# A change to a kernel

A Trainium2 kernel in raw Bass. Each change is traced through the code before it is run; then its result is given, and at the end why.

## The inputs

From the reference program:

~~~python
D_MODEL = 1024
BATCH = 1
SEQ = 2048
DEPTH = 1
DEC_BATCH = 1
DEC_SEQ = 64
PAST_LEN = 1024
CHUNK = 64
D_MIX = D_MODEL
D_CONV = D_MIX // 2
CONV_GROUPS = 8
CONV_W = 3
D_GLA = D_MIX - D_CONV
N_HEADS = 4
HEAD_V = D_GLA // N_HEADS
HEAD_K = HEAD_V // 2
D_QK = N_HEADS * HEAD_K
GATE_RANK = 16
GATE_TAU = 16.0
D_FF = 2816
FFN_CONV_W = 3
EPS = 1e-6
D_IN_PROJ = 3 * D_CONV + 2 * D_QK + D_GLA + GATE_RANK + D_GLA
SPLITS = list(np.cumsum([D_CONV, D_CONV, D_CONV, D_QK, D_QK, D_GLA, GATE_RANK])[:].tolist())
kernel_name = "hybrid_conv_gla_streaming_encoder_step"
_drawn_inputs = setup_inputs
def setup_inputs(seed: int = 0) -> dict:
    key = jax.random.key(seed)
    ks = jax.random.split(key, 20)
    f32 = jnp.float32
    nrm = lambda k, s, sc: jax.random.normal(k, s, f32) * sc
    return {
        "x_prompt": nrm(ks[0], (BATCH, SEQ, D_MODEL), 1.0),
        "x_sample": nrm(ks[1], (DEC_BATCH, DEC_SEQ, D_MODEL), 1.0),
        "state_conv": nrm(ks[2], (DEPTH, DEC_BATCH, CONV_W - 1, D_CONV), 1.0),
        "state_gla": nrm(ks[3], (DEPTH, DEC_BATCH, N_HEADS, HEAD_K, HEAD_V), 1.0),
        "state_ffn_conv": nrm(ks[4], (DEPTH, DEC_BATCH, FFN_CONV_W - 1, 2 * D_FF), 1.0),
        "w_in": nrm(ks[5], (DEPTH, D_MODEL, D_IN_PROJ), D_MODEL ** -0.5),
        "w_alpha": nrm(ks[6], (DEPTH, GATE_RANK, D_QK), GATE_RANK ** -0.5),
        "b_alpha": nrm(ks[7], (DEPTH, D_QK), 0.01),
        "conv_w": nrm(ks[8], (DEPTH, CONV_W, D_CONV), CONV_W ** -0.5),
        "g_conv": 1.0 + nrm(ks[9], (DEPTH, D_CONV), 0.02),
        "g_gla": 1.0 + nrm(ks[10], (DEPTH, HEAD_V), 0.02),
        "w_out": nrm(ks[11], (DEPTH, D_MIX, D_MODEL), D_MIX ** -0.5),
        "norm1": 1.0 + nrm(ks[12], (DEPTH, D_MODEL), 0.02),
        "norm2": 1.0 + nrm(ks[13], (DEPTH, D_MODEL), 0.02),
        "w_up": nrm(ks[14], (DEPTH, D_MODEL, 2 * D_FF), D_MODEL ** -0.5),
        "ffn_conv_w": nrm(ks[15], (DEPTH, FFN_CONV_W, 2 * D_FF), FFN_CONV_W ** -0.5),
        "w_down": nrm(ks[16], (DEPTH, D_FF, D_MODEL), D_FF ** -0.5),
        "final_norm": 1.0 + nrm(ks[17], (D_MODEL,), 0.02),
    }
def setup_inputs(seed=0):
    import zlib
    import numpy as np
    out = dict(_drawn_inputs(seed))
    spreads = {}
    factors = {'b_alpha': 8.0, 'g_conv': 4.526, 'g_gla': 6.947, 'norm2': 2.73, 'final_norm': 2.863}
    for name, (base, spread) in spreads.items():
        noise = np.random.default_rng([zlib.crc32(name.encode()), seed]).standard_normal(out[name].shape)
        drawn = base * np.exp(spread * noise) if base else spread * noise
        out[name] = __import__('jax').numpy.asarray(drawn.astype(out[name].dtype))
    for name, factor in factors.items():
        out[name] = (out[name] * factor).astype(out[name].dtype)
    return out
~~~

## The kernel

This version passes the check below. Parts that the changes do not touch are left out, as marked.

~~~python
from contextlib import ExitStack
import concourse.bass as bass
from concourse import mybir
F32 = mybir.dt.float32
F32R = mybir.dt.float32r
U32 = mybir.dt.uint32
ACT = mybir.ActivationFunctionType
ALU = mybir.AluOpType
P = 128
D = 1024
KT = D // P
SEQ = 2048
DEC = 64
D_CONV = 512
CJ = D_CONV // P
HEADS = 4
HK = 64
HV = 128
RANK = 16
TAU = 16.0
D_FF = 2816
NF = D_FF // P
# ... lines 23 to 27 left out
C_V = C_K + HEADS * HK
C_GR = C_V + HEADS * HV
C_R = C_GR + RANK
NB = 3
# ... lines 32 to 34 left out
TILES = [6, 6, 5]
NCOL = [768, 768, 580]
HALF = [384, 384, 290]
CHUNKS = [[(0, h), (h, h)] for h in HALF]
Z_CHUNKS = [[(0, 256), (256, 512)], [(0, 256), (256, 512)], [(0, 256), (256, 324)]]
WMAX = 768
CMAX = 384
# ... lines 42 to 44 left out
PIECES = [{2: [(0, 128)], 4: [(128, 128)], 6: [(256, 128)]},
# ... lines 46 to 55 left out
NP = 7
# ... lines 57 to 62 stand in the diff
LAST_HEAD_SHARE = [0, 0, 0, 2, 2, 2, 2]
# ... lines 64 to 70 left out
    return next(c for c, (c0, n) in enumerate(CHUNKS[b]) if col < c0 + n)
# ... lines 72 to 74 left out
    c0, n = chunk
# ... lines 76 to 78 left out
def is_last(f):
    return isinstance(f, int) and f == NF - 1
# ... lines 81 to 95 left out
def wait(eng, sem, value):
    if isinstance(value, int) and value <= 0:
        return
    eng.wait_ge(sem, value)
def build(nc, x_prompt, x_sample, state_conv, state_gla, state_ffn, w_in, w_alpha, b_alpha, conv_w,
          g_conv, g_gla, w_out, norm1, norm2, w_up, ffn_conv_w, w_down, final_norm,
          y_prompt, y_sample, conv_prompt, gla_prompt, ffn_prompt, conv_sample, gla_sample, ffn_sample):
    with ExitStack() as ctx:
        def sem(name):
            return ctx.enter_context(nc.semaphore(name))
        def place(name, at, shape, dt=F32):
            size = 4
            for n in shape[1:]:
                size *= n
            return nc.alloc_sbuf_tensor_at(name, shape, dt, offset=at), -(-(at + size) // 32) * 32
        at = -(-nc.sbuf_base // 32) * 32
        gain, at = place("gain", at, [P, D])
        ident, at = place("ident", at, [P, P])
        params, at = place("params", at, [P, 12, 2 * NF])
        ffn_half, at = place("ffn_half", at, [P, 2, 2, 2 * NF])
        ffn_tail, at = place("ffn_tail", at, [P, 2, 2 * NF])
        ffn_tail_s, at = place("ffn_tail_s", at, [P, 2, 2 * NF])
        conv_tail, at = place("conv_tail", at, [P, 2, CJ])
        conv_tail_s, at = place("conv_tail_s", at, [P, 2, CJ])
        eps_t, at = place("eps_t", at, [P, 1])
        ssq, at = place("ssq", at, [P, 8])
        msq, at = place("msq", at, [P, 8])
        rstd, at = place("rstd", at, [P, 8])
        decay, at = place("decay", at, [P, 2, 2])
# ... lines 125 to 134 stand in the diff
        raw, at = place("raw", at, [P, SLOTS, D])
        gla_y_at = at
        gla_y, at = place("gla_y", gla_y_at, [P, HEADS, WMAX])
        conv_y, at = place("conv_y", at, [P, CJ, WMAX])
        raw_gr, _ = place("raw_gr", at - 4 * KT * RANK, [P, KT, RANK])
        rows, _ = place("rows", gla_y_at, [2 * NF, 12, P])
        xs_b, _ = place("xs_b", gla_y_at + 16 * WMAX, [P, 4, WMAX])
        xs_last, _ = place("xs_last", gla_y_at, [P, 4, WMAX])
        xo, x_end = place("xo", x_at, [P, NP, 2, 4 * CMAX], F32R)
        xo_raw, _ = place("xo_raw", x_at, [P, NP, 2, 4 * CMAX])
# ... lines 145 to 147 left out
        resid, then = place("resid", at, [P, max(TILES), D])
# ... lines 149 to 151 left out
        at = then
        a_at = at
        conv_u, at = place("conv_u", a_at, [P, 2 + WMAX])
        rs_conv, _ = place("rs_conv", a_at, [P, WMAX])
        squares, at = place("squares", a_at, [P, D])
        t_at = at
        gate_in, at = place("gate_in", t_at, [2 * RANK, WMAX])
        lg, at = place("lg", at, [P, 2 * P])
        soft, at = place("soft", at, [P, 2 * P])
        b_cum, at = place("b_cum", at, [P, 2, P])
        q_exp, at = place("q_exp", at, [P, 2, 2, P])
        k_exp, at = place("k_exp", at, [P, 2, P])
        k_end, at = place("k_end", at, [P, 2, P])
        k_end_t, at = place("k_end_t", at, [P, HEADS, 2, HK])
        att, at = place("att", at, [P, HEADS, P])
        o_sq, t_end = place("o_sq", at, [P, HEADS, P])
        x_in, at = place("x_in", t_at, [P, NX, D])
        conv_sq, _ = place("conv_sq", at, [P, CJ, CMAX])
        x_n, at = place("x_n", at, [P, 2, D])
        at = max(at, t_end)
        tst, at = place("tst", at, [P, 4, 4, CMAX])
        tri, at = place("tri", at, [P, P])
        ones, at = place("ones", at, [P, P])
        gla_s, at = place("gla_s", at, [P, 2, HV])
        gla_s_smp, at = place("gla_s_smp", at, [P, 2, HV])
        w_al, at = place("w_al", at, [2 * RANK, 2 * P])
        w_gr, at = place("w_gr", at, [P, KT, 2 * RANK], F32R)
        b_al, a_end = place("b_al", at, [P, 2 * P])
        up_u, at = place("up_u", a_at, [P, 2, 2 + WMAX])
        up_y, at = place("up_y", at, [P, 2, WMAX])
        y_n, at = place("y_n", at, [P, 2, D])
        wd_raw, at = place("wd_raw", at, [P, D])
        wd_hi, at = place("wd_hi", at, [P, 2, D], F32R)
        wd_lo, at = place("wd_lo", at, [P, 2, D], F32R)
        hid_hi, at = place("hid_hi", at, [P, 2, WMAX], F32R)
        hid_lo, at = place("hid_lo", at, [P, 2, WMAX], F32R)
        tails_out, _ = place("tails_out", a_at, [2 * NF, 8, P])
        assert at <= a_end
        wu_raw, at = place("wu_raw", a_end, [P, 4, 512])
        wu_sum, at = place("wu_sum", at, [P, 4, 512])
        gain_2, _ = place("gain_2", at - 4 * D, [P, D])
        xs_a, _ = place("xs_a", a_end, [P, 4, WMAX])
        squares_2, _ = place("squares_2", x_at, [P, D])
# ... lines 195 to 201 stand in the diff
        lo_ready = [sem(f"lo_ready{s}") for s in range(SLOTS)]
        rows_zero, rows_ready, consts_ready, small_ready = sem("rows_zero"), sem("rows_ready"), sem("consts_ready"), sem("small_ready")
        rows_turned, params_ready = sem("rows_turned"), sem("params_ready")
        gain_ready, gain_2_ready = sem("gain_ready"), sem("gain_2_ready")
        gr_loaded, gr_high, gr_ready = sem("gr_loaded"), sem("gr_high"), sem("gr_ready")
        stored = [sem("stored0"), sem("stored1")]
        states_stored = sem("states_stored")
        tails_turned, tails_ready = sem("tails_turned"), sem("tails_ready")
        mid_stored, ops_stored, sums_stored = sem("mid_stored"), sem("ops_stored"), sem("sums_stored")
        gap_zero, x_sums = sem("gap_zero"), sem("x_sums")
# ... lines 212 to 214 left out
            def wait(self, eng, name, value):
                if self.base[name] + value > 0:
                    eng.wait_ge(self.sems[name], self.base[name] + value)
# ... lines 218 to 223 left out
                        "turned": 2 * tiles, "hi": 2 * tiles, "lo": 2 * tiles}
# ... lines 225 to 260 left out
        mix_sems = {name: sem(f"mix_{name}") for name in mix_counts(0)}
        first = [Norm(b, 0) for b in range(NB)]
        second = [Norm(b, 1) for b in range(NB)]
        final = [Norm(b, 2) for b in range(NB)]
        mixes = [Counts(mix_sems, {name: sum(mix_counts(blk)[name] for blk in range(b)) for name in mix_sems})
                 for b in range(NB)]
        up_done = sem("up_done")
        r1_read, c11_read = sem("r1_read"), sem("c11_read")
# ... lines 269 to 276 stand in the diff
        xo_high, xo_low_v, xo_low_p = sem("xo_high"), sem("xo_low_v"), sem("xo_low_p")
        resid_ready = [sem("resid_ready0"), sem("resid_ready1")]
        DOWN_BEFORE = [sum(2 * TILES[blk] * NF for blk in range(b)) for b in range(NB)]
# ... lines 280 to 301 left out
        def units(b):
            def v_unit(slot):
                src = w_in[0, 2 * slot * P:2 * (slot + 1) * P, C_V:C_V + HEADS * HV].rearrange("(k p) c -> p k c", p=P)
# ... lines 305 to 326 left out
        def load_unit(sp, unit):
            src, s, n = unit
# ... lines 329 to 333 left out
        def high_unit(act, unit, used=None):
            _, s, n = unit
# ... lines 336 to 339 left out
        def low_unit(pool, unit):
            _, s, n = unit
# ... lines 342 to 346 left out
        def mix_events(b):
            groups = [(j, m, c) for j in range(CJ) for m in range(3) for c in range(len(CHUNKS[b]))]
            steps = [(s, t) for t in range(TILES[b]) for s in ("XYZ" if tile_cols(b, t)[1] == P else "XZ")]
# ... lines 350 to 359 left out
        def low_part(eng, n, c0, w):
            return eng.tensor_tensor(xt_lo[:, HEADS + n, c0:c0 + w], gla_y[:, n, c0:c0 + w],
                                     xt_hi[:, HEADS + n, c0:c0 + w].bitcast(F32), ALU.subtract)
        def down_before(b, f):
            return DOWN_BEFORE[b] + f * (2 * TILES[b])
        def before(b, f, n):
# ... lines 366 to 371 stand in the diff
            return sum((TILES[blk] + 1 - t % 2) // 2 for blk in range(b)) + t // 2
        def tap_cols(b):
            return BTS[b] if b < NB - 1 else BTS[b] + GAP + DEC
        def wu_source(i):
            tile, n = (wu_raw, A_RAW[i]) if i in A_RAW else (wu_sum, A_SUM[i])
            return tile[:, n, :]
        def up_load(b, f):
            return [w_up_v[:, :, bass.ds(m * D_FF + f * P, P)] for m in range(2)]
# ... lines 380 to 385 left out
        def _(sp):
            def load_gain(src):
                sp.dma_start(gain[:, :], src.partition_broadcast(P)).then_inc(gain_ready, 16)
            def load_parameters():
                sp.wait_ge(rows_zero, 1)
                with nc.allow_non_contiguous_dma(reason="small parameters"):
# ... lines 392 to 397 left out
                    sp.dma_start(rows[0:CJ, G_CONV, :], g_conv[0].rearrange("(f p) -> f p", p=P)).then_inc(rows_ready, 16)
# ... lines 399 to 413 stand in the diff
            def store_result(b, t):
                final[b].wait(sp, "scaled", t + 1)
                m = tile_cols(b, t)[1]
                sp.dma_start(y_rows(b, t), y_n[0:m, t % 2, :]).then_inc(stored[t % 2], 16)
            for b in range(NB):
                mix, n1, n2 = mixes[b], first[b], second[b]
                prep = units(b)
                nt, c = TILES[b], HALF[b]
                def load_x(i, blk):
                    t = FIRST_ORDER[blk][i]
                    m = tile_cols(blk, t)[1]
                    sp.dma_start(x_in[0:m, i % NX, :], x_rows(blk, t)).then_inc(first_sems[f"loaded{i % NX}"], 16)
# ... lines 426 to 428 left out
                for t in range(0 if b else nt):
                    n1.wait(sp, "scaled", t - NX + 1)
# ... lines 431 to 495 left out
                for j, t in enumerate(LAST_ORDER[b]):
                    if b + 1 < NB and NX + j < TILES[b + 1]:
                        first[b + 1].wait(sp, "scaled", j + 1)
# ... lines 499 to 502 left out
                if b == NB - 1:
                    mix.wait(sp, "out_done", 8 * nt)
                    n2.wait(sp, "squared", nt)
                    for i in range(3, 5):
                        load_x_op(0, i)
# ... lines 508 to 553 stand in the diff
                    store_result(b - 1, t)
                    if t < TILES[b]:
                        load_resid(b, t)
            for b in range(NB):
                last = b == NB - 1
# ... lines 559 to 566 stand in the diff
                    sp.wait_ge(tails_ready, 2)
# ... lines 568 to 575 left out
            for par in range(2):
                sp.wait_ge(stored[par], 16 * sum((nt + 1 - par) // 2 for nt in TILES))
        @block.gpsimd
        def _(pool):
# ... lines 580 to 593 left out
            for b in range(NB):
                mix, n1, n2 = mixes[b], first[b], second[b]
# ... lines 596 to 631 left out
                for n in range(CJ):
                    mix.wait(pool, "y_hi", len(head_parts(b)) + n + 1)
                    mix.inc(pool.tensor_tensor(xt_lo[:, n, 0:ncol], conv_y[:, n, 0:ncol],
                                               xt_hi[:, n, 0:ncol].bitcast(F32), ALU.subtract), "y_lo")
# ... lines 636 to 638 left out
                if b == NB - 1:
                    mix.wait(pool, "y_lo", HEADS - 2 + CJ)
                    mix.wait(pool, "y_lo_first", 2 * nch)
# ... lines 642 to 652 stand in the diff
                pool.wait_ge(xo_high, NP * b + i + 1)
                v = [t[:, XO_AT[i], n, :].rearrange("p (k c) -> p k c", k=4)[:, :, 0:c] for t, n in ((xo, 1), (xo_raw, 1), (xo, 0))]
                for k in range(4):
                    last = pool.tensor_tensor(v[0][:, k], v[1][:, k], v[2][:, k].bitcast(F32), ALU.subtract)
                last.then_inc(xo_low_p, 1)
            def low_hidden(b, f, par):
# ... lines 659 to 667 left out
            def low_down(g, par):
                pool.wait_ge(wd_high, g + 1)
                for r in (slice(0, 512), slice(512, 1024)):
                    last = pool.tensor_tensor(wd_lo[:, par, r], wd_raw[:, r], wd_hi[:, par, r].bitcast(F32), ALU.subtract)
                last.then_inc(wd_low, 1)
# ... lines 673 to 699 stand in the diff
            for b in range(NB):
                last = b == NB - 1
                ffn_step(b, 0, 0)
                ffn_step(b, 1, 1)
                ffn_loop(pool, lambda f, d: ffn_step(b, f, d))
                ffn_step(b, NF - 2, 0)
# ... lines 706 to 708 left out
        def _(act):
# ... lines 710 to 716 left out
            def norm_copy(norm, i, b, t, halves):
                c0, m = tile_cols(b, t)
                for h in range(2):
                    norm.wait(act, "turned", 2 * i + h + 1)
# ... lines 721 to 723 left out
            def first_rstd(b, i):
                m = tile_cols(b, FIRST_ORDER[b][i])[1]
                first[b].wait(act, "scaled", i - 1 if b == 0 else 0)
                first[b].wait(act, f"loaded{i % NX}", 16 * (i // NX + 1))
                norm_rstd(first[b], i, m, x_in[0:m, i % NX, :], squares[0:m, :])
            def first_high(b, i):
# ... lines 730 to 742 stand in the diff
                v = [t[:, XO_AT[i], n, :].rearrange("p (k c) -> p k c", k=4)[:, :, 0:c] for t, n in ((xo, 0), (xo_raw, 1))]
                act.activation(v[0], v[1], ACT.Copy).then_inc(xo_high, 1)
# ... lines 745 to 751 left out
            def earlier_rows(b, m, f):
# ... lines 753 to 755 left out
                if b == NB - 1:
                    n = 2 + BTS[b]
                    act.activation(up_u[:, m, n:n + GAP], at_column(params[:, FFN_PREV:FFN_PREV + 2], col), ACT.Copy).then_inc(gap_rows, 1)
# ... lines 759 to 773 left out
            def high_hidden(b, f, par):
                g = b * NF + f
                act.wait_ge(gated, g + 1)
                prev = before(b, f, 1)
                if prev:
                    wait(act, down_done, down_before(*prev))
                n = BTS[b]
# ... lines 781 to 786 stand in the diff
                final[b].wait(act, "scaled", t - 1)
# ... lines 788 to 790 left out
            for b in range(NB):
                mix, n1, n2 = mixes[b], first[b], second[b]
# ... lines 793 to 796 left out
                def read_group(g):
# ... lines 798 to 800 left out
                    src = ps[:, g % 4, 0:w]
# ... lines 802 to 900 left out
                for ev in mix_events(b):
                    if ev[0] == "G":
                        _, j, m, c = ev
# ... lines 904 to 916 left out
                    more = t + 1 < nt
# ... lines 918 to 962 left out
                for j in range(nt + 2):
                    if j < nt:
                        m = tile_cols(b, order[j])[1]
                        n2.wait(act, "scaled", j - 1)
# ... lines 967 to 970 left out
                    if j == nt and nxt:
                        for i in (3, 4):
                            for u in units(nxt)["norm1", i]:
                                high_unit(act, u, (mix, "out_done", 8 * nt))
                    if j >= 2:
                        norm_copy(n2, j - 2, b, order[j - 2], (stash(b, 0), stash(b, 1)))
                    if nxt and NX <= j + 2 < TILES[nxt]:
# ... lines 978 to 1013 stand in the diff
                    high_x(b, 4)
                if edge == 1 and b:
                    act.preload_act_table_set("natural_log_exp_and_others")
# ... lines 1017 to 1027 stand in the diff
                earlier_rows(b, 0, f)
# ... lines 1029 to 1044 stand in the diff
                    for t in range(4, TILES[b - 1]):
                        final_rstd(b - 1, t)
                    act.preload_act_table(ACT.Silu)
                if edge == NF - 1 and b + 1 < NB:
# ... lines 1049 to 1052 left out
                act.wait_ge(c21_read, g + 1)
                wait(act, gated, g)
# ... lines 1055 to 1061 stand in the diff
                if edge == 0 and b:
                    act.preload_act_table_set("natural_log_exp_and_others")
# ... lines 1064 to 1080 left out
        def _(pe):
# ... lines 1082 to 1108 left out
            for b in range(NB):
                mix, n1, n2 = mixes[b], first[b], second[b]
# ... lines 1111 to 1227 left out
                for ev in mix_events(b):
                    if ev[0] == "G":
                        _, j, m, c = ev
# ... lines 1231 to 1240 left out
                    more = t + 1 < nt
# ... lines 1242 to 1284 left out
            def up_product(b, par, i):
# ... lines 1286 to 1292 stand in the diff
                nt = TILES[b]
                for n in share:
                    t, h = n // 2, n % 2
                    c0, m = tile_cols(b, t)
                    bank = 4 + (par * 2 * nt + n) % 4
                    pe.wait_ge(bank_free, down_before(b, f) + n + 1)
# ... lines 1299 to 1305 left out
                    last.then_inc(down_done, 1)
            def down_ready(b, f):
                g = b * NF + f
                pe.wait_ge(h_lo, g + 1)
                pe.wait_ge(wd_low, g + 1)
            def ffn_step(b, f, par):
                g = b * NF + f
                edge = f if isinstance(f, int) else None
                prev, prev2 = before(b, f, 1), before(b, f, 2)
                tails = tail_shares(*prev2) if prev2 else None
# ... lines 1316 to 1322 stand in the diff
                        else:
                            pe.wait_ge(xo_low_p, len(LOW_BY_P) * b + LOW_BY_P.index(i) + 1)
                    if i == 0:
                        wait(pe, c11_read, g - 1)
                    if i == 1:
                        wait(pe, c21_read, g)
                    if i == 2:
                        pe.wait_ge(r1_read, g + 1)
                    if i == 3:
                        pe.wait_ge(r2_read, g + 1)
                    if i == 4:
                        wait(pe, c12_read, g)
                    if i == 5:
                        pe.wait_ge(r3_read, g + 1)
                    if i == 6:
                        pe.wait_ge(c22_read, g + 1)
                    up_product(b, par, i).then_inc(up_done, 1)
                    if edge == 0 and b == 0 and i < 2:
                        turn_2(NB - 1, TILES[NB - 1] - 2 + i)
                    if prev2:
                        down(*prev2, par, tails[i])
                    if prev and heads[i]:
                        if not ready:
                            down_ready(*prev)
                        ready = True
                        down(*prev, 1 - par, heads[i])
# ... lines 1349 to 1364 left out
            for i in range(8):
                src = (ffn_tail, ffn_tail_s, conv_tail, conv_tail_s)[i // 2]
# ... lines 1367 to 1372 left out
        def _(dve):
# ... lines 1374 to 1381 left out
            def first_low(b, i):
                c0, m = tile_cols(b, FIRST_ORDER[b][i])
                norm = first[b]
                for h in range(2):
                    norm.wait(dve, "hi", 2 * i + h + 1)
# ... lines 1387 to 1390 left out
            def low_x(b, i):
                c = HALF[b]
                dve.wait_ge(xo_high, NP * b + i + 1)
                v = [t[:, XO_AT[i], n, :].rearrange("p (k c) -> p k c", k=4)[:, :, 0:c] for t, n in ((xo, 1), (xo_raw, 1), (xo, 0))]
                dve.tensor_tensor(v[0], v[1], v[2].bitcast(F32), ALU.subtract).then_inc(xo_low_v, 1)
            def sum_up(g, part):
# ... lines 1397 to 1405 stand in the diff
                else:
                    dve.tensor_tensor(s3, a0, g0, ALU.subtract).then_inc(wu_summed, 1)
                    dve.wait_ge(wu_summed, 4 * g + 2)
                    dve.tensor_tensor(s4, a1, s2, ALU.subtract).then_inc(wu_summed, 1)
            for b in range(NB):
                mix, n1, n2 = mixes[b], first[b], second[b]
# ... lines 1412 to 1482 left out
                for ev in mix_events(b):
                    if ev[0] == "G":
                        _, j, m, c = ev
# ... lines 1486 to 1489 left out
                        src = ps[:, gi % 3, 0:w]
# ... lines 1491 to 1520 left out
                    more = t + 1 < nt
# ... lines 1522 to 1541 left out
                def add_out(p, t):
                    m = tile_cols(b, t)[1]
                    for h in range(2):
                        s = slice(h * 512, (h + 1) * 512)
                        mix.wait(dve, "out_done", n_out + h + 1)
                        prev = x_in[0:m, 1 + t % 2, s] if p == 0 else resid[0:m, t, s]
                        mix.inc(dve.tensor_tensor(resid[0:m, t, s], ps[0:m, (n_out + h) % 4, :], prev, ALU.add), "out_read")
                    return n_out + 2
                for p in range(3):
                    for t in range(nt):
# ... lines 1552 to 1562 left out
                                                      ALU.add), "csum")
# ... lines 1564 to 1570 stand in the diff
                    t1, t2, t3, n4 = (tst[:, n, :, c0:c0 + w] for n in range(4))
                    dve.tensor_tensor(t1, c, a, ALU.subtract).then_inc(x_sums, 1)
                    dve.tensor_tensor(t3, d, c, ALU.subtract).then_inc(x_sums, 1)
                    dve.wait_ge(x_sums, done + 1)
                    dve.tensor_tensor(t2, d, t1, ALU.subtract).then_inc(x_sums, 1)
                    dve.wait_ge(x_sums, done + 3)
                    dve.tensor_tensor(n4, bb, t2, ALU.subtract).then_inc(x_sums, 1)
                    return done + 4
                order = LAST_ORDER[b]
                dve.wait_ge(gain_2_ready, 16)
                wait(dve, sums_stored, 16 * 4 * b)
# ... lines 1582 to 1588 left out
                for j in range(nt + 3):
# ... lines 1590 to 1595 left out
                    if b == NB - 1 and j == 1:
                        sum_up(0, 0)
                    if b == NB - 1 and j == 4:
                        low_x(0, 1)
                    if 1 <= j <= nt:
# ... lines 1601 to 1615 stand in the diff
                    t, h = n // 2, n % 2
                    m = tile_cols(b, t)[1]
                    s = slice(h * 512, (h + 1) * 512)
                    dve.wait_ge(down_done, down_before(b, f) + (n + 1))
                    bank = 4 + (par * 2 * nt + n) % 4
# ... lines 1621 to 1646 left out
            def put(b, m, bank, part, done):
                h = HALF[b]
                if b < NB - 1:
                    last = dve.tensor_tensor(up_u[:, m, 2 + h:2 + 2 * h], ps[:, bank, 0:h], part[:, 0:h], ALU.add)
                else:
                    n, s = BTS[b] - h, BTS[b] - h + GAP
                    dve.tensor_tensor(up_u[:, m, 2 + h:2 + h + n], ps[:, bank, 0:n], part[:, 0:n], ALU.add)
# ... lines 1654 to 1661 stand in the diff
                edge = f if isinstance(f, int) else None
                prev, prev2 = before(b, f, 1), before(b, f, 2)
                tails = tail_shares(*prev2) if prev2 else None
                heads = head_shares(*prev) if prev else None
                at_last = edge == NF - 1 and b + 1 < NB
                def adds(i):
                    if prev2:
                        add_down(*prev2, par, tails[i])
                    if prev:
                        add_down(*prev, 1 - par, heads[i])
                if prev:
                    finish_up(*prev)
                if edge == 0 and b:
                    low_x(b, 3)
                adds(0)
# ... lines 1677 to 1682 stand in the diff
                adds(1)
                if b == 0 and not is_last(f):
                    sum_up(g + 1, 0)
                    sum_up(g + 1, 1)
                adds(2)
                dve.wait_ge(up_done, NP * g + 4)
                dve.tensor_tensor(r_3[:, 0:h], ps[:, 1, 0:h], r_1[:, 0:h], ALU.add).then_inc(r3_read, 1)
# ... lines 1690 to 1692 left out
                dve.wait_ge(up_done, NP * g + 5)
# ... lines 1694 to 1758 left out
~~~

## The check

Each version is built for the chip and then run in the instruction-level simulator with its race detector on. The run must end, and the outputs must be finite and agree with the reference within bounds. A version can fail by a data race, a semaphore race, a deadlock, NaN or inf, wrong values, a read of memory that it has not written, or a refusal by the build. The simulator fills memory that was never written with NaN and refuses most reads of bytes that still belong to an earlier tile.

## Change 1, to the kernel above

~~~diff
--- before.py
+++ after.py
@@ -57,6 +57,8 @@
 S1, S2, S3, S4 = 0, 1, 2, 3
 A_RAW = {0: 0, 2: 1, 5: 3}
 A_SUM = {1: S2, 3: S3, 4: S1, 6: S4}
+WQ_AT = [0, 1, 4, 5, 2, 3, 6]
+SPLIT = [tuple(range(NP)), tuple(A_RAW), tuple(A_RAW)]
 X_SUM = {4: 0, 1: 1, 3: 2, 5: 3}
 HEAD_SHARE = {12: [0, 0, 0, 0, 1, 2, 2], 10: [0, 0, 0, 0, 1, 1, 2]}
 TAIL_SHARE = {12: [2, 2, 2, 1, 0, 0, 0], 10: [2, 2, 1, 1, 0, 0, 0]}
@@ -125,10 +127,11 @@
         w_at = at
         w_hi, w_mid = place("w_hi", w_at, [P, SLOTS, D], F32R)
         w_lo, at = place("w_lo", w_mid, [P, SLOTS, D], F32R)
-        wq_hi, r1_at = place("wq_hi", w_at, [P, NP, 512], F32R)
-        wq_lo, r2_at = place("wq_lo", w_mid, [P, NP, 512], F32R)
-        r_1, _ = place("r_1", r1_at, [P, CMAX])
-        r_2, _ = place("r_2", r2_at, [P, CMAX])
+        wq, r_at = place("wq", w_at, [P, NP, 2, 512], F32R)
+        wq_raw, _ = place("wq_raw", w_at, [P, NP, 2, 512])
+        r_1, r_at = place("r_1", r_at, [P, CMAX])
+        r_2, r_at = place("r_2", r_at, [P, CMAX])
+        assert r_at <= at
         x_at = at
         xt_hi, at = place("xt_hi", x_at, [P, KT, WMAX], F32R)
         xt_lo, at = place("xt_lo", at, [P, KT, WMAX], F32R)
@@ -195,7 +198,7 @@
         assert at <= nc.sbuf_usable_end
         ps = ctx.enter_context(nc.psum_tensor("ps", [P, 8, 512], F32))
         x_mid = nc.dram_tensor("x_mid", [SEQ + DEC, D], F32).ap()
-        w_sums = nc.dram_tensor("w_sums", [NF, P, 4, 512], F32).ap()
+        w_ops = nc.dram_tensor("w_ops", [NF, 1 + len(A_SUM), P, 2, 512], F32).ap()
         x_ops = nc.dram_tensor("x_ops", [NB, NP, P, 4, CMAX], F32).ap()
         raw_ready = [sem(f"raw_ready{s}") for s in range(SLOTS)]
         hi_ready = [sem(f"hi_ready{s}") for s in range(SLOTS)]
@@ -269,8 +272,10 @@
         r2_read, r3_read, c22_read, c21_read, c12_read = (sem(f"{n}_read") for n in ("r2", "r3", "c22", "c21", "c12"))
         halo, gap_rows, y_g, y_a, taps_g, taps_a = sem("halo"), sem("gap_rows"), sem("y_g"), sem("y_a"), sem("taps_g"), sem("taps_a")
         silu, gated, h_hi, h_lo = sem("silu"), sem("gated"), sem("h_hi"), sem("h_lo")
-        wu_loaded, wu_summed, wu_hi, wu_lo = sem("wu_loaded"), sem("wu_summed"), sem("wu_hi"), sem("wu_lo")
-        wu_stored, wu_cached = sem("wu_stored"), sem("wu_cached")
+        wu_summed, wu_hi, wu_lo = sem("wu_summed"), sem("wu_hi"), sem("wu_lo")
+        wu_loaded = [sem("wu_loaded0"), sem("wu_loaded1")]
+        op_stored = [sem(f"op_stored{n}") for n in range(len(A_SUM))]
+        op_loaded = [sem(f"op_loaded{n}") for n in range(len(A_SUM))]
         wd_loaded, wd_high, wd_low = sem("wd_loaded"), sem("wd_high"), sem("wd_low")
         down_done, bank_free, down_half = sem("down_done"), sem("bank_free"), sem("down_half")
         xo_loaded = [sem(f"xo_loaded{i}") for i in range(NP)]
@@ -366,6 +371,11 @@
             if not isinstance(f, int) or f >= n:
                 return b, f - n
             return (b - 1, NF + f - n) if b else None
+        def after(b, f):
+            return (b + 1, 0) if is_last(f) else (b, f + 1)
+        def splits(b, f, i):
+            steps = NP * f if b == 0 else NP * NF + len(A_RAW) * ((b - 1) * NF + f)
+            return steps + sum(n <= i for n in SPLIT[b])
         def sums_before(b):
             return sum(4 * sum(len(v) for v in PIECES[blk].values()) for blk in range(b))
         def stores_before(b, t):
@@ -399,15 +409,26 @@
                     sp.dma_start(rows[0:1, G_GLA, :], g_gla).then_inc(rows_ready, 16)
             def load_up(b, f):
                 for m, src in enumerate(up_load(b, f)):
-                    sp.dma_start(wu_raw[:, 2 * m:2 * m + 2, :].rearrange("p n (k c) -> p (n k) c", c=P), src).then_inc(wu_loaded, 16)
-            def store_sums(f):
-                sp.dma_start(w_sums[bass.ds(f, 1)].rearrange("o p n c -> p (o n) c"), wu_sum[:, :, :]).then_inc(wu_stored, 16)
-            def load_sums(f):
-                sp.dma_start(wu_sum[:, :, :], w_sums[bass.ds(f, 1)].rearrange("o p n c -> p (o n) c")).then_inc(wu_cached, 16)
+                    sp.dma_start(wu_raw[:, 2 * m:2 * m + 2, :].rearrange("p n (k c) -> p (n k) c", c=P), src).then_inc(wu_loaded[m], 16)
+            def load_up_first(b, f):
+                sp.dma_start(wu_raw[:, 0:2, :].rearrange("p n (k c) -> p (n k) c", c=P), up_load(b, f)[0]).then_inc(wu_loaded[0], 16)
+            def load_up_last(b, f):
+                sp.dma_start(wu_raw[:, 3, :].rearrange("p (k c) -> p k c", c=P), up_load(b, f)[1][:, 4:8]).then_inc(wu_loaded[1], 16)
+            def kept(f, i):
+                return w_ops[bass.ds(f, 1), 1 + A_SUM[i]].rearrange("o p s c -> p (o s) c")
+            def store_op(f, i):
+                sp.wait_ge(wu_lo, splits(0, f, i))
+                sp.dma_start(kept(f, i), wq_raw[:, WQ_AT[i]]).then_inc(op_stored[A_SUM[i]], 16)
+            def load_op(b, f, i):
+                sp.wait_ge(up_done, NP * (b * NF + f - 1) + i + 1)
+                sp.wait_ge(op_stored[A_SUM[i]], 16 * NF)
+                sp.dma_start(wq_raw[:, WQ_AT[i]], kept(f, i)).then_inc(op_loaded[A_SUM[i]], 16)
             def load_x_op(b, i):
                 c = HALF[b]
                 sp.dma_start(xo_raw[:, XO_AT[i], 1, :].rearrange("p (k c) -> p k c", k=4)[:, :, 0:c],
                              x_ops[b, i, :, :, 0:c]).then_inc(xo_loaded[i], 16)
+            def load_down(f):
+                sp.dma_start(wd_raw[:, :], w_down[0, bass.ds(f * P, P), :]).then_inc(wd_loaded, 16)
             def load_resid(b, t):
                 m = tile_cols(b, t)[1]
                 sp.dma_start(resid[0:m, t, :], mid_rows(b, t)).then_inc(resid_ready[t // 4], 16)
@@ -508,46 +529,58 @@
                 n2.wait(sp, "hi", 2 * nt)
                 for i, half, c0 in ((0, 0, 0), (2, 1, 0), (6, 1, c)):
                     sp.dma_start(x_ops[b, i, :, :, 0:c], stash(b, half)[:, :, c0:c0 + c]).then_inc(ops_stored, 16)
+                if b == NB - 1:
+                    sp.wait_ge(wu_lo, splits(0, 0, 5))
+                    load_up(0, 1)
                 sp.wait_ge(x_sums, sums_before(b + 1))
+                if b == NB - 1:
+                    sp.wait_ge(ops_stored, 16 * 3 * NB)
+                    for i in range(5, NP):
+                        load_x_op(0, i)
                 for i, n in X_SUM.items():
                     sp.dma_start(x_ops[b, i, :, :, 0:c], tst[:, n, :, 0:c]).then_inc(sums_stored, 16)
-            sp.wait_ge(ops_stored, 16 * 3 * NB)
-            for i in range(5, NP):
-                load_x_op(0, i)
-            sp.wait_ge(sums_stored, 16 * 4 * NB)
+                if b == NB - 1:
+                    second[b].wait(sp, "turned", 2 * nt)
+                    sp.wait_ge(sums_stored, 16 * 4 * NB)
+                    load_down(0)
             sp.wait_ge(states_stored, 16 * 2)
-            second[NB - 1].wait(sp, "turned", 2 * TILES[NB - 1])
             sp.wait_ge(mid_stored, 16 * sum(TILES))
-            sp.wait_ge(wu_summed, 4)
-            store_sums(0)
-            sp.wait_ge(wu_lo, 6)
-            load_up(0, 1)
-            def ffn_step(b, f, more=True):
+            def ffn_step(b, f, more=True, load=True):
                 g = b * NF + f
-                if isinstance(f, int) and f == 0 and b == 0:
+                edge = f if isinstance(f, int) else None
+                if b == 0 and edge == 0:
+                    for i in (1, 3, 4):
+                        store_op(f, i)
                     for t in range(TILES[0]):
                         load_resid(0, t)
-                wait(sp, wd_low, g)
-                sp.dma_start(wd_raw[:, :], w_down[0, bass.ds(f * P, P), :]).then_inc(wd_loaded, 16)
-                last_f = is_last(f)
-                if last_f and b + 1 < NB:
-                    for i in range(NP):
+                else:
+                    wait(sp, wd_low, g)
+                    load_down(f)
+                if b == 0:
+                    store_op(f, 6)
+                nb, nf = after(b, f)
+                then = after(nb, nf)
+                for i in range(NP):
+                    if edge == NF - 1 and b + 1 < NB:
                         sp.wait_ge(up_done, NP * g + i + 1)
                         load_x_op(b + 1, i)
-                if b < NB - 1 or not last_f:
-                    if b or last_f:
-                        sp.wait_ge(wu_lo, NP * (g + 1))
-                        sp.wait_ge(wu_stored, 16 * NF)
-                        load_sums(0 if last_f else f + 1)
-                    else:
-                        sp.wait_ge(wu_summed, 4 * (g + 2))
-                        store_sums(f + 1)
-                if isinstance(f, int) and f == 1 and b:
-                    results(b, range(2, TILES[b - 1]))
-                if more:
-                    sp.wait_ge(wu_lo, NP * (g + 1) + 6)
-                    load_up(b, f + 2 if not isinstance(f, int) or f + 2 < NF else f + 2 - NF)
-                if isinstance(f, int) and f == 0 and b:
+                    if more and i in A_SUM:
+                        if nb:
+                            load_op(nb, nf, i)
+                        elif i < 6:
+                            store_op(nf, i)
+                    if load and nb and i == 2:
+                        sp.wait_ge(wu_lo, splits(nb, nf, 2))
+                        load_up_first(*then)
+                    if load and nb and i == 5:
+                        sp.wait_ge(wu_lo, splits(nb, nf, 5))
+                        load_up_last(*then)
+                    if edge == 1 and b and i in (1, 3):
+                        results(b, range(i + 1, min(i + 3, TILES[b - 1])))
+                if load and not nb:
+                    sp.wait_ge(wu_lo, splits(nb, nf, 5))
+                    load_up(*then)
+                if edge == 0 and b:
                     results(b, range(2))
             def results(b, tiles):
                 for t in tiles:
@@ -559,8 +592,8 @@
                 ffn_step(b, 0)
                 ffn_step(b, 1)
                 ffn_loop(sp, lambda f, d: ffn_step(b, f))
-                ffn_step(b, NF - 2, more=not last)
-                ffn_step(b, NF - 1, more=not last)
+                ffn_step(b, NF - 2, load=not last)
+                ffn_step(b, NF - 1, more=not last, load=not last)
             b = NB - 1
             for t in range(TILES[b]):
                 if t == TILES[b] - 1:
@@ -642,11 +675,13 @@
                     for t in (xs_last, xs_b):
                         pool.memset(t[:, :, BTS[b]:BTS[b] + GAP], 0.0).then_inc(gap_zero, 1)
                         pool.memset(t[:, :, BTS[b] + GAP + DEC:ncol], 0.0).then_inc(gap_zero, 1)
-            def low_up(g, i):
-                pool.wait_ge(wu_hi, NP * g + i + 1)
+            def low_up(b, f, i):
+                if i not in SPLIT[b]:
+                    return
+                pool.wait_ge(wu_hi, splits(b, f, i))
                 src = wu_source(i)
                 for r in (slice(0, 256), slice(256, 512)):
-                    last = pool.tensor_tensor(wq_lo[:, i, r], src[:, r], wq_hi[:, i, r].bitcast(F32), ALU.subtract)
+                    last = pool.tensor_tensor(wq[:, WQ_AT[i], 1, r], src[:, r], wq[:, WQ_AT[i], 0, r].bitcast(F32), ALU.subtract)
                 last.then_inc(wu_lo, 1)
             def low_x(b, i):
                 c = HALF[b]
@@ -673,27 +708,24 @@
             mixes[NB - 1].wait(pool, "cy", CJ)
             pool.memset(up_u[:, :, 0:GAP], 0.0).then_inc(halo, 1)
             mixes[NB - 1].wait(pool, "out_done", 6 * TILES[NB - 1])
-            low_up(0, 0)
-            low_up(0, 1)
+            low_up(0, 0, 0)
+            low_up(0, 0, 1)
             low_x(0, 2)
-            low_up(0, 2)
-            low_up(0, 3)
-            mixes[NB - 1].wait(pool, "out_done", 8 * TILES[NB - 1])
-            low_up(0, 4)
-            low_up(0, 5)
+            for i in range(2, NP - 1):
+                low_up(0, 0, i)
             def ffn_step(b, f, par, more=True):
                 g = b * NF + f
                 first_f = isinstance(f, int) and f == 0
                 prev = before(b, f, 1)
-                low_up(g, NP - 1)
+                low_up(b, f, NP - 1)
                 if prev:
                     low_hidden(*prev, 1 - par)
                 if first_f:
                     low_x(b, 4)
                 for i in range(NP - 1):
                     if more:
-                        low_up(g + 1, i)
-                    if i == 4:
+                        low_up(*after(b, f), i)
+                    if i == (5 if first_f and b == 0 else 4):
                         low_down(g, par)
                 if is_last(f) and b + 1 < NB:
                     low_x(b + 1, 2)
@@ -730,13 +762,23 @@
                 norm_copy(first[b], i, b, FIRST_ORDER[b][i], (xt_hi[:, 0:4], xt_hi[:, 4:8]))
             def at_column(t, col):
                 return t[:, :, bass.ds(col, 1)].rearrange("p a b -> p (a b)")
-            def sums_ready(g, n, cached):
-                if cached:
-                    act.wait_ge(wu_cached, 16 * (g - NF + 1))
+            def high_up(b, f, i):
+                if i not in SPLIT[b]:
+                    return
+                g = b * NF + f
+                if i in A_RAW:
+                    act.wait_ge(wu_loaded[A_RAW[i] // 2], 16 * (g + 1))
+                    if b == 0 and i == 5:
+                        act.wait_ge(wu_summed, 4 * g + 4)
                 else:
-                    act.wait_ge(wu_summed, 4 * g + n + 1)
-            def high_up(g, i):
-                act.activation(wq_hi[:, i, :], wu_source(i), ACT.Copy).then_inc(wu_hi, 1)
+                    act.wait_ge(wu_summed, 4 * g + A_SUM[i] + 1)
+                    wait(act, op_stored[A_SUM[i]], 16 * g)
+                act.activation(wq[:, WQ_AT[i], 0], wu_source(i), ACT.Copy).then_inc(wu_hi, 1)
+            def keep_first_product(b, g, par):
+                h = HALF[b]
+                act.wait_ge(up_done, NP * g + 1)
+                wait(act, c21_read, g)
+                act.activation(r_1[:, 0:h], ps[:, 3 * par, 0:h], ACT.Copy).then_inc(r1_read, 1)
             def high_x(b, i):
                 c = HALF[b]
                 act.wait_ge(xo_loaded[i], 16 * (b + 1))
@@ -781,6 +823,12 @@
                 if b == NB - 1:
                     act.activation(hid_s[:, par, 0:DEC], up_y[:, 0, n + GAP:n + GAP + DEC], ACT.Copy)
                 act.activation(hid_hi[:, par, 0:n], up_y[:, 0, 0:n], ACT.Copy).then_inc(h_hi, 1)
+            def high_down(b, f, par):
+                act.wait_ge(wd_loaded, 16 * (b * NF + f + 1))
+                prev = before(b, f, 1)
+                if prev:
+                    wait(act, down_done, down_before(*prev))
+                act.activation(wd_hi[:, par, :], wd_raw[:, :], ACT.Copy).then_inc(wd_high, 1)
             def final_rstd(b, t):
                 m = tile_cols(b, t)[1]
                 act.wait_ge(bank_free, 4 + down_before(b, NF - 1) + 2 * (t + 1))
@@ -978,36 +1026,33 @@
                         first_rstd(nxt, j + 2)
                     if b == NB - 1:
                         if j == 1:
-                            act.wait_ge(wu_loaded, 32)
-                            high_up(0, 0)
+                            high_up(0, 0, 0)
+                            high_up(0, 0, 1)
                         if j == 2:
                             high_x(0, 1)
                         if j == 3:
-                            act.wait_ge(wu_summed, S2 + 1)
-                            high_up(0, 1)
-                        if j == 4:
                             high_x(0, 2)
-                        if j == 5:
-                            high_up(0, 2)
+                        if j == nt:
+                            mix.wait(act, "out_done", 8 * nt)
+                            high_up(0, 0, 2)
+                            keep_first_product(0, 0, 0)
             act.preload_act_table(ACT.Silu)
-            act.wait_ge(wu_summed, S3 + 1)
-            high_up(0, 3)
+            high_up(0, 0, 3)
             high_x(0, 3)
-            mixes[NB - 1].wait(act, "out_done", 8 * TILES[NB - 1])
-            high_up(0, 4)
-            high_up(0, 5)
+            high_up(0, 0, 4)
+            high_up(0, 0, 5)
             def ffn_step(b, f, par, more=True):
                 g = b * NF + f
                 h = HALF[b]
                 edge = f if isinstance(f, int) else None
+                first_of_all = b == 0 and edge == 0
                 prev = before(b, f, 1)
+                nb, nf = after(b, f)
                 if prev:
                     finish_up(*prev)
-                act.wait_ge(up_done, NP * g + 1)
-                wait(act, c21_read, g)
-                act.activation(r_1[:, 0:h], ps[:, 3 * par, 0:h], ACT.Copy).then_inc(r1_read, 1)
-                sums_ready(g, S4, b > 0)
-                high_up(g, 6)
+                if not first_of_all:
+                    keep_first_product(b, g, par)
+                high_up(b, f, 6)
                 if prev:
                     high_hidden(*prev, 1 - par)
                 if edge == 0:
@@ -1017,11 +1062,10 @@
                     final_rstd(b - 1, 2)
                     final_rstd(b - 1, 3)
                 if more:
-                    act.wait_ge(wu_loaded, 32 * (g + 2))
-                    high_up(g + 1, 0)
+                    act.wait_ge(up_done, NP * g + 1)
+                    high_up(nb, nf, 0)
                     act.wait_ge(up_done, NP * g + 2)
-                    sums_ready(g + 1, S2, b > 0 or is_last(f))
-                    high_up(g + 1, 1)
+                    high_up(nb, nf, 1)
                 act.wait_ge(up_done, NP * g + 3)
                 wait(act, taps_a, 2 * g)
                 act.activation(up_u[:, 0, 2:2 + h], ps[:, 3 * par, 0:h], ACT.Copy).then_inc(c11_read, 1)
@@ -1029,16 +1073,13 @@
                 if edge == 0:
                     high_x(b, 5)
                 if more:
-                    high_up(g + 1, 2)
+                    high_up(nb, nf, 2)
                     act.wait_ge(up_done, NP * g + 4)
-                    sums_ready(g + 1, S3, b > 0 or is_last(f))
-                    high_up(g + 1, 3)
+                    high_up(nb, nf, 3)
                     act.wait_ge(up_done, NP * g + 5)
-                    high_up(g + 1, 4)
-                act.wait_ge(wd_loaded, 16 * (g + 1))
-                if prev:
-                    wait(act, down_done, down_before(*prev))
-                act.activation(wd_hi[:, par, :], wd_raw[:, :], ACT.Copy).then_inc(wd_high, 1)
+                    high_up(nb, nf, 4)
+                if not first_of_all:
+                    high_down(b, f, par)
                 if edge == 0:
                     high_x(b, 6)
                 if edge == 1 and b:
@@ -1055,7 +1096,9 @@
                 taps_start(b, 1, f).then_inc(y_g, 1)
                 if more:
                     act.wait_ge(up_done, NP * g + 6)
-                    high_up(g + 1, 5)
+                    high_up(nb, nf, 5)
+                if first_of_all:
+                    high_down(b, f, par)
                 if edge == NF - 1 and b + 1 < NB:
                     high_x(b + 1, 2)
                     high_x(b + 1, 3)
@@ -1286,7 +1329,7 @@
                 c = HALF[b]
                 bank = {0: 3 * par, 2: 3 * par, 4: 2, 6: 2}.get(i, 1)
                 return product(ps[:, bank, 0:c], [
-                    (wq_hi[:, i, k * P:(k + 1) * P], wq_lo[:, i, k * P:(k + 1) * P],
+                    (wq[:, WQ_AT[i], 0, k * P:(k + 1) * P], wq[:, WQ_AT[i], 1, k * P:(k + 1) * P],
                      xo[:, XO_AT[i], 0, k * CMAX:k * CMAX + c], xo[:, XO_AT[i], 1, k * CMAX:k * CMAX + c]) for k in range(4)],
                     first=i in (0, 1, 4), skip=True)
             def down(b, f, par, share):
@@ -1316,7 +1359,10 @@
                 heads = head_shares(*prev) if prev else None
                 ready = False
                 for i in range(NP):
-                    pe.wait_ge(wu_lo, NP * g + i + 1)
+                    if i in SPLIT[b]:
+                        pe.wait_ge(wu_lo, splits(b, f, i))
+                    else:
+                        pe.wait_ge(op_loaded[A_SUM[i]], 16 * (g - NF + 1))
                     if edge == 0:
                         if i in LOW_BY_V:
                             pe.wait_ge(xo_low_v, len(LOW_BY_V) * b + LOW_BY_V.index(i) + 1)
@@ -1397,9 +1443,9 @@
                 a0, a1, g0, g1 = (wu_raw[:, n, :] for n in range(4))
                 s1, s2, s3, s4 = (wu_sum[:, n, :] for n in range(4))
                 if part == 0:
-                    dve.wait_ge(wu_loaded, 32 * (g + 1))
+                    for loaded in wu_loaded:
+                        dve.wait_ge(loaded, 16 * (g + 1))
                     wait(dve, wu_lo, NP * g)
-                    wait(dve, wu_stored, 16 * g)
                     dve.tensor_tensor(s1, g0, g1, ALU.add).then_inc(wu_summed, 1)
                     dve.wait_ge(wu_summed, 4 * g + 1)
                     dve.tensor_tensor(s2, s1, a0, ALU.subtract).then_inc(wu_summed, 1)
@@ -1564,7 +1610,7 @@
                         if p == 0 and t == nt - 1:
                             conv_norm()
                 done = sums_before(b)
-                def combine(c0, w):
+                def combine(b, c0, w, done):
                     h = HALF[b]
                     a, bb = (stash(b, half)[:, :, c0:c0 + w] for half in range(2))
                     c, d = (stash(b, half)[:, :, h + c0:h + c0 + w] for half in range(2))
@@ -1601,15 +1647,16 @@
                         m = tile_cols(b, order[j - 1])[1]
                         n2.buffer_free(dve, "turned", j - 1)
                         norm_scale(n2, j - 1, m, resid[0:m, order[j - 1], :], gain_2, x_n)
-                    if b == NB - 1:
-                        for c0, w in PIECES[b].get(j - 2, []):
-                            n2.wait(dve, "hi", 2 * (j - 2))
-                            done = combine(c0, w)
+                    if b == NB - 1 and j == nt:
+                        n2.wait(dve, "scaled", nt)
+                        sum_up(0, 1)
+                        n2.wait(dve, "hi", 2 * 3)
+                        done = combine(b, *PIECES[b][3][0], done)
                 if nxt:
                     for n, piece in PIECES[b].items():
                         n2.wait(dve, "hi", 2 * n)
                         for c0, w in piece:
-                            done = combine(c0, w)
+                            done = combine(b, c0, w, done)
             def add_down(b, f, par, share):
                 nt = TILES[b]
                 for n in share:
@@ -1654,8 +1701,10 @@
                     last = dve.tensor_tensor(up_u[:, m, 2 + h + s:2 + h + s + DEC], ps[:, bank, s:s + DEC], part[:, s:s + DEC], ALU.add)
                 last.then_inc(done, 1)
             dve.memset(msq[:, 0:1], 0.0).then_inc(bank_free, 4)
-            sum_up(0, 1)
             low_x(0, 3)
+            def last_combine():
+                second[NB - 1].wait(dve, "hi", 2 * TILES[NB - 1])
+                combine(NB - 1, *PIECES[NB - 1][5][0], sums_before(NB - 1) + 4)
             def ffn_step(b, f, par, more=True):
                 g = b * NF + f
                 h = HALF[b]
@@ -1677,6 +1726,8 @@
                 dve.wait_ge(up_done, NP * g + 2)
                 dve.wait_ge(r1_read, g + 1)
                 dve.tensor_tensor(r_2[:, 0:h], ps[:, 1, 0:h], r_1[:, 0:h], ALU.add).then_inc(r2_read, 1)
+                if edge == 0 and b == 0:
+                    last_combine()
                 if edge == 1 and b:
                     final_scale(b - 1, 2)
                     final_scale(b - 1, 3)
~~~

### Trace

1. Hunks in order.
- Constants: `WQ_AT`, `SPLIT` (block 0 splits all seven operands, later blocks only 0, 2, 5).
- `wq`/`wq_raw` replace `wq_hi`/`wq_lo`; `r_1`, `r_2` move behind them.
- DRAM `w_ops` replaces `w_sums`.
- Semaphores: `wu_loaded[0..1]`, `op_stored[0..3]`, `op_loaded[0..3]`.
- Helpers `after`, `splits`.
- SP: `load_up_first`, `load_up_last`, `store_op`, `load_op`, `load_down`; new tail of the last block; new `ffn_step`.
- Pool: `low_up` by `splits`; one `out_done` wait removed; `low_down` moved at step 0.
- ACT: `high_up`, `keep_first_product`, `high_down`; prologue reordered.
- PE: reads `wq`; waits `wu_lo` or `op_loaded`.
- DVE: `sum_up` waits; `sum_up(0, 1)` and one `combine` at `j == nt`; `last_combine` inside step 0.

2. Layout. `D` is 1024 and the old `wq_hi` plus `r_1` fitted in `w_hi`; with four slots `w_hi` is 16384 bytes. `SLOTS` itself is left out. `wq` takes 7·4096 = 28672 bytes, `r_1` and `r_2` 1536 each: 31744 ≤ 32768, so the assert holds. Positions 0–3 cover `w_hi` slots 0–3, positions 4–6 cover `w_lo` slots 0–2, `r_1` and `r_2` lie in `w_lo` slot 3. Operands 0, 1 (positions 0, 1) and 2, 3 (positions 4, 5) use slots 0 and 1 only.

3. Counts. `splits(0, f, i)` = 7f+i+1. `splits(1, 0, i)` = 154 + 1, 2, 3 for i = 0, 2, 5. ACT and Pool both skip the same operands, so `wu_hi` and `wu_lo` step alike, in the order 0..5 then 6 of the same step for block 0. `op_loaded` at g = 22 is awaited at 16, matching the first `load_op`.

4. Are late slots overwritten while the output projection reads them? ACT waits `out_done` 8·nt before `high_up(0, 0, 2)`, and operands 4, 5 follow on ACT. Pool's `low_up(0, 0, 4)` waits `wu_hi` ≥ 5, which inherits that wait, so the removed Pool wait is covered. Operand 1's high part writes the upper half of `w_hi` slot 1 at `j == 1`; operand 0's low part writes into `w_hi` slot 0 after Pool's `out_done` 6·nt. The wait for this on ACT, in the `j` loop, is left out.

5. Can `high_up(0, 0, 1)` at `j == 1` stall? It needs `wu_summed` ≥ 2, from `sum_up(0, 0)` at DVE `j == 1`, which precedes `norm_scale(0)` and needs only the loads. No cycle forms.

6. `keep_first_product(0, 0, 0)` at ACT `j == nt` (5) waits `up_done` ≥ 1. PE runs product 0, then `turn_2(NB - 1, 3)`. ACT's `norm_copy(j - 2 = 3)` comes earlier in the same `j = 5` body and waits `turned` ≥ 7, i.e. the turn of index 3. That turn follows product 0 on PE, and product 0 needs `wu_lo` ≥ 1 and the x operand 0, both issued earlier. After that PE waits `wu_lo` ≥ 2, available, runs product 1 into bank 1, then `turn_2` of index 4. ACT `j = 6` copies it. Product 2 waits `r1_read` ≥ 1, given at `j = 5`. The chain resolves.

7. DVE `j == 5`: `sum_up(0, 1)` writes `s3`, `s4`, which are `wu_sum` slots 2, 3, and `gain_2` is placed at `at - 4 * D`, the same bytes. The `scaled` ≥ nt wait follows the last `norm_scale`, which closes that reuse. `combine` waits `hi` ≥ 6, from ACT `j = 4`. The keys 3 and 5 of `PIECES[2]` are left out; two pieces give 8 counts, consistent with `sums_before(NB - 1) + 4`.

8. SP tail. `wu_lo` ≥ 6 needs `high_up(0, 0, 5)`, after ACT's loop and `high_x(0, 3)`, loaded earlier, and `wu_summed` ≥ 4. `load_up(0, 1)` overwrites `wu_raw`; all readers (sums ≥ 4, high and low of 0, 2, 5) are behind that count. `xs_a` aliases `wu_raw`, but the first `load_up` already took those bytes.

9. Does `x_sums` form a cycle? SP waits for `last_combine`, which sits in DVE step 0 after `r2_read`. Before it DVE needs `low_x(0, 3)` (ACT `high_x(0, 3)`), `up_done` ≥ 2 and `r1_read`; all come without SP. Then SP loads x operands 5, 6, stores sums, and `load_down(0)`. ACT step 0: `high_up(0, 0, 6)`, `high_x(4)`, `high_up(0, 1, 0)` (load issued in step 8), `high_up(0, 1, 1)` needs `wu_summed` ≥ 6 and `op_stored[S2]` ≥ 16. `sum_up(1, ·)` follows `last_combine` and needs `wu_lo` ≥ 7, from Pool's `low_up(0, 0, 6)`. `store_op(0, 1)` follows `load_down(0)` on SP, which needs only `turned` and `sums_stored`. PE meanwhile needs nothing from those for products 2–4. No cycle.

10. Does `last_combine` read or write reused bytes? `tst` lies beyond x_in, x_n: offset 4096 + tiles, overlapping the FFN area (`wd_hi`, `wd_lo`, `hid_hi`, `hid_lo`). `load_down(0)` waits `sums_stored` 16·12; `wd_hi`, `wd_lo` follow it through `wd_loaded`. `hid_hi` is first written at step 1, after ACT's `high_down(0, 0)`. `up_u`, `up_y`, `r_3` placement against `tst`: `up_u` ends at 6160 and `up_y` at about 12.3 KiB from `a_at`, while `x_in` plus `x_n` push `tst` past 16 KiB; `r_3` is left out. `load_resid` follows on SP after `x_sums`. The `stash` definition is left out.

11. Operand reuse in block 0. `store_op(f, i)` reads `wq_raw` after `wu_lo`; the next `high_up` waits `op_stored` ≥ 16g, and Pool's low write follows through `wu_hi`. PE reads of operand 6: `high_up(b, f, 6)` follows `keep_first_product`'s wait on `up_done` ≥ 7g+1, past product 6 of g−1. Each `op_stored` has one store in flight, since the next requires the ACT wait.

12. `load_op` waits the previous product of that operand and `op_stored` ≥ 352, then writes `wq_raw`. At g = 21, `store_op(21, 6)` is issued before the loop, so the count arrives. Successive loads on one semaphore are separated by PE's wait and `up_done`. The bytes were written under `wq` and read under `wq_raw`, same addresses, fully written; slot 0 of `w_ops` is never read.

13. `wu_loaded` counts. One increment of each per step. At g = 20, `nb` = 0 loads (0, 22→`after(0, 21)` = (1, 0)) in full. At g = 21, `load_up_first` waits `splits(1, 0, 2)` = 156, after reads of slots 0, 1; `load_up_last` waits 157, after slot 3. Is 156 reachable there? ACT `high_up(1, 0, 2)` needs `up_done` ≥ 7g+3 and, at the last edge, earlier ACT lines only. Pool reaches `low_up(·, 5)` after `low_down(g)`, whose `load_down(f)` opens the SP step. In the loop, f+1 = 21 arrives only at `NF - 2`, passed as an int, so `is_last` works; `then` inside the loop reaches f+2 ≤ 21.

14. `results` at edge 1 moves into the `i` loop: tiles 2, 3 at i = 1, tiles 4, 5 at i = 3. Tiles 2, 3 are scaled after `r2_read`. Tiles 4, 5 need `final_rstd` after `high_down`, and product progress needs `op_loaded` for step g, issued a step earlier. `load_resid` therefore comes without a cycle.

15. Weighing. No certain fault appears in the printed lines. The riskiest new accesses are `load_op` into `wq_raw`, closed by `sp.wait_ge(up_done, NP * (b * NF + f - 1) + i + 1)`, and the delayed `last_combine` on `tst`, closed by the `sums_stored` wait before `load_down(0)`. Residual risk lies in the early operand 1 write and aliases whose lines are left out. The forecast is a pass.

Verdict before the run: it passes the check (chance of passing: 62 in 100).

### Result

The version read memory that it had not written, or went out of bounds.

~~~text
RuntimeError: Attempt to read data for sbuf tensor wq_raw_65 (id: 22) accessed memory that's potentially conflicting with
  - wq_64 (line 112, 
~~~

## Trying a fix

The message, cut after `wq_64 (line 112,`, says that a read through `wq_raw_65` met bytes belonging to `wq_64`. `wq` and `wq_raw` are two tensors placed at `w_at`. ACT's `high_up` writes half 0 and Pool's `low_up` half 1, both as `wq`; then the added `store_op` reads both as `wq_raw`. The semaphore order is right, but the tensor is not the bytes' owner. Step 12 dismissed this as the same addresses. `xo_raw` differs: Pool reads there what its DMA wrote. The mirrored slip is `load_op`: it writes `wq_raw`, and `up_product` reads `wq`. A repair must give writer and reader one tensor. Both DMAs therefore take `wq` with `.bitcast(F32)`, which keeps the DRAM side's dtype and needs no cast; the alias goes.

~~~diff
--- before.py
+++ after.py
@@ -129,5 +129,4 @@
         w_lo, at = place("w_lo", w_mid, [P, SLOTS, D], F32R)
         wq, r_at = place("wq", w_at, [P, NP, 2, 512], F32R)
-        wq_raw, _ = place("wq_raw", w_at, [P, NP, 2, 512])
         r_1, r_at = place("r_1", r_at, [P, CMAX])
         r_2, r_at = place("r_2", r_at, [P, CMAX])
@@ -419,9 +418,9 @@
             def store_op(f, i):
                 sp.wait_ge(wu_lo, splits(0, f, i))
-                sp.dma_start(kept(f, i), wq_raw[:, WQ_AT[i]]).then_inc(op_stored[A_SUM[i]], 16)
+                sp.dma_start(kept(f, i), wq[:, WQ_AT[i]].bitcast(F32)).then_inc(op_stored[A_SUM[i]], 16)
             def load_op(b, f, i):
                 sp.wait_ge(up_done, NP * (b * NF + f - 1) + i + 1)
                 sp.wait_ge(op_stored[A_SUM[i]], 16 * NF)
-                sp.dma_start(wq_raw[:, WQ_AT[i]], kept(f, i)).then_inc(op_loaded[A_SUM[i]], 16)
+                sp.dma_start(wq[:, WQ_AT[i]].bitcast(F32), kept(f, i)).then_inc(op_loaded[A_SUM[i]], 16)
             def load_x_op(b, i):
                 c = HALF[b]
~~~

Store and load now reach the bytes through `wq`, the tensor that ACT and Pool write and PE reads, so both ownership conflicts go. Addresses, counts and waits stay as they were. The new risk is a build refusal of a plain F32 DMA write into an F32R matmul operand. The first fault stopped the run early, so a race on an alias in left-out lines could still show, `last_combine` on `tst` among them. A pass is more likely than not. Chance of passing: 66 in 100.

The patched version passed the check.

The pass confirms that one tensor name for writers and readers satisfies the ownership check; the version was not run on a chip. Store and load were patched together, so the run does not prove the `load_op` hunk needed alone. Bytes, counts and waits are the same as before, so the patch quiets the check and changes nothing the program does. It gives up no overlap and no part of the change.

## Why change 1 failed

The stated check decides: most reads, the store's here among them, may not meet bytes that still belong to another tensor. Before the change the sums were stored from `wu_sum`, the name they were written under. The code orders each store behind both writes through `wu_lo`, so only the checker objects. For both DMAs the F32 view matters: by the Trainium skill, "DMA: Bandwidth & Descriptors", a DMA whose source dtype differs from its destination dtype casts, a float32r destination always casts, and only GpSimd-issued DMAs cast.

The trace in hindsight. Step 12 quoted the right fact, "written under `wq` and read under `wq_raw`", and took matching addresses for enough. Step 11 traced `store_op` for ordering only. Listing the writers of `wq_raw` would have shown one, `load_op`, which waits `op_stored` ≥ 352 and so follows all 22 stores of that operand. Step 15 then ranked the write in `load_op` as a main risk and omitted the earlier read. Its "No certain fault appears in the printed lines" is false: the two writes under `wq` and the read under `wq_raw` all stand in the diff.

Three smaller errors did not affect the forecast. Step 4 puts operand 1's high part in the upper half of `w_hi` slot 1; a slot is 4096 bytes, so `wq[:, 1, 0]` is bytes 4096 to 6143, the lower half. Step 10's "about 12.3 KiB" is 6176 + 6144 = 12320 bytes, 12.0 KiB. Its "offset 4096 + tiles" leaves out the 3104 bytes of `conv_u` ahead of `squares`: `x_in` starts 7200 bytes past `a_at`.

To carry over. When a change adds a second tensor name over the same SBUF bytes, check for each read that the last write of those bytes was made under the name being read. Here a `bitcast` view of the one tensor passed the simulator's ownership check where a second `place` did not.
